# A change to a kernel

A Trainium2 kernel in Tile. Each change is traced through the code before it is run; then its result is given, and at the end why.

## The inputs

From the reference program:

~~~python
D_MODEL = 2048
BATCH = 1
SEQ = 256
DEPTH = 1
ATT_HEADS = 8
ATT_KV_HEADS = 2
HEAD_DIM = 128
IDX_HEADS = 8
IDX_DIM = 64
TOPK_MAX = 256
Q_BLOCK = 128
ROPE_THETA = 10000.0
ATT_SCALE = HEAD_DIM ** -0.5
IDX_SCALE = (IDX_HEADS * IDX_DIM) ** -0.5
HG_HEADS = 8
HG_KEY_DIM = 128
HG_VAL_DIM = 128
HG_CHUNK = 64
N_GROUPS = 4
EXPERTS_PER_GROUP = 8
N_EXPERTS = N_GROUPS * EXPERTS_PER_GROUP
EXPERT_FF = D_MODEL // 4
EPS = 1e-6
IN_SPLITS = (ATT_HEADS * HEAD_DIM, ATT_KV_HEADS * HEAD_DIM, ATT_KV_HEADS * HEAD_DIM,
             IDX_HEADS * IDX_DIM, IDX_DIM, IDX_HEADS,
             HG_HEADS * HG_KEY_DIM, HG_HEADS * HG_KEY_DIM, HG_HEADS * HG_VAL_DIM, HG_HEADS * HG_VAL_DIM,
             D_MODEL, D_MODEL)
IN_WIDTH = sum(IN_SPLITS)
kernel_name = 'hybrid_dsa_hgrn2_hmoe_block'
_first_inputs = setup_inputs
_narrow_inputs = setup_inputs
~~~

The reference program's inputs, by name, type and shape:

~~~text
x: float32 [1, 256, 2048]
c: float32 [1, 2048]
positions: int32 [1, 256]
w_ada: float32 [1, 2048, 12288]
b_ada: float32 [1, 12288]
g_norm1: float32 [1, 2048]
w_in: float32 [1, 2048, 10312]
g_head: float32 [1, 8, 128]
hg_lower_bounds: float32 [2, 1024]
w_attn_up: float32 [1, 1024, 2048]
w_hgrn_up: float32 [1, 1024, 2048]
w_out: float32 [1, 2048, 2048]
g_norm2: float32 [1, 2048]
w_router_group: float32 [1, 2048, 4]
b_router_group: float32 [1, 4]
w_router_expert: float32 [1, 2048, 32]
b_router_expert: float32 [1, 32]
w_exp_gate: float32 [1, 32, 2048, 512]
w_exp_up: float32 [1, 32, 2048, 512]
w_exp_down: float32 [1, 32, 512, 2048]
g_final: float32 [2048]
~~~

## The kernel

This version passes the check below. Parts that the changes do not touch are left out, as marked.

~~~python
from contextlib import ExitStack
import numpy as np
import concourse.bass as bass
from concourse import mybir
F32 = mybir.dt.float32
F32R = mybir.dt.float32r
I32 = mybir.dt.int32
AF = mybir.ActivationFunctionType
OP = mybir.AluOpType
AX = mybir.AxisListType
PSUM = bass.MemoryType.PSUM
D = 2048
S = 256
KT = D // 128
EPS = 1e-6
ATT_SCALE = 128 ** -0.5
IDX_SCALE = 512 ** -0.5
TOPK = 64
NEG = -1.0e30
LOWEST = -3.0e38
TAKEN = -3.3e38
C_HQ, C_HF, C_HI, C_HOG, C_GA, C_GH = 2120, 3144, 4168, 5192, 6216, 8264
N_EXP, CAP, FF = 32, 64, 512
R2 = 7
def _two_pi():
    parts, rest = [], 2 * np.pi
    for _ in range(2):
        m, e = np.frexp(rest)
        p = float(np.ldexp(np.floor(m * 4096), e - 12))
        parts.append(p)
        rest -= p
    return parts + [float(np.float32(rest))]
TWO_PI = _two_pi()
K_ID, K_IOTA, K_KEEP = 0, 128, 192
K_U, K_V, K_SU, K_NC, K_INV, K_CH, K_N = 192, 320, 448, 576, 704, 800, 802
def constants():
    k = np.zeros((128, K_N), np.float32)
# ... lines 38 to 43 left out
    k[:, K_NC:K_NC + 128] = i[None, :] > i[:, None]
    for c0, dim in ((K_INV, 128), (K_INV + 64, 64)):
        k[:, c0:c0 + dim // 2] = np.power(np.float32(10000.0), -np.arange(0, dim, 2, dtype=np.float32) / np.float32(dim))
    k[:, K_IOTA:K_IOTA + 64] = np.arange(64)
    k[:, K_CH] = i < 64
    k[:, K_CH + 1] = i >= 64
    return k
class Block:
    def __init__(self, nc, tc, a, tap=None):
        self.nc, self.tc, self.a = nc, tc, a
        self.tap = tap or (lambda name, ap: None)
        with ExitStack() as ctx:
            self.ctx = ctx
            self.cst = ctx.enter_context(tc.tile_pool(name="cst", bufs=1))
            self.big = ctx.enter_context(tc.tile_pool(name="big", bufs=1))
            self.psum = ctx.enter_context(tc.tile_pool(name="ps", bufs=1, space=PSUM))
            self.n = 0
            self.sec = "a"
            with tc.tile_pool(name="dense", bufs=1, reuse_waits="tile") as self.dn:
                self.prepare()
                self.router_weights()
                self.first_columns()
                self.side = [self.attention(), self.hgrn()]
                self.middle_columns()
                self.merge()
                self.project()
            with tc.tile_pool(name="moe", bufs=1, reuse_waits="tile") as self.moe:
                self.experts()
    def name(self, s):
        self.n += 1
        return f"{self.sec}_{s}{self.n}"
    def t8(self, shape, dt=F32):
        return self.big.tile(shape, dt, name=self.name("t8"), tag="t8", bufs=8)
    def t2(self, shape, dt=F32, tag="t2"):
        return self.dn.tile(shape, dt, name=self.name("t2"), tag=tag, bufs=25)
    def t1(self, shape, dt=F32):
        return self.dn.tile(shape, dt, name=self.name("t1"), tag="t1", bufs=6)
    def sm(self, shape, dt=F32):
        n = int(np.prod(shape[1:]))
        return self.dn.tile(shape, dt, name=self.name("sm"), tag="sm" if n <= 32 else "smm", bufs=40 if n <= 32 else 8)
    def keep(self, shape, dt=F32):
        return self.cst.tile(shape, dt, name=self.name("c"))
    def keepd(self, shape, dt=F32):
        return self.dn.tile(shape, dt, name=self.name("d"))
    def step(self, n=1):
        sec = self.sec
        for _ in range(n):
            while self.side:
                try:
                    next(self.side[0])
                    break
                except StopIteration:
                    self.side.pop(0)
        self.sec = sec
    def acc(self):
        return self.psum.tile([128, 512], F32, name=self.name("acc"), tag="acc", bufs=4)
    def misc(self):
        return self.psum.tile([128, 512], F32, name=self.name("ps"), tag="misc", bufs=3)
    def adabank(self):
        return self.psum.tile([128, 512], F32, name=self.name("ada"), tag="ada", bufs=1)
    def unit(self, src, shape):
        t = self.big.tile(shape, F32, name=self.name("u"), tag="ring", bufs=4)
        self.nc.sync.dma_start(t, src)
        return t
    def rsqrt(self, v, n):
        nc = self.nc
        sh = self.sm([128, 32], I32)
        nc.vector.tensor_scalar(sh[:, :n], v.bitcast(I32), 1, None, op0=OP.logical_shift_right)
        yi = self.sm([128, 32], I32)
        nc.vector.tensor_scalar(yi[:, :n], sh[:, :n], -1.0, float(0x5F3759DF), op0=OP.mult, op1=OP.add)
        y = yi.bitcast(F32)[:, :n]
        t = self.sm([128, 32])
        for _ in range(3):
            if n <= 2:
                for i in range(n):
                    nc.vector.scalar_tensor_tensor(t[:, i:i + 1], y[:, i:i + 1], v[:, i:i + 1], y[:, i:i + 1],
                                                   op0=OP.mult, op1=OP.mult)
            else:
                nc.vector.tensor_mul(t[:, :n], y, y)
                nc.vector.tensor_mul(t[:, :n], t[:, :n], v)
# ... lines 124 to 126 left out
    def mean_eps(self, ss, n):
        v = self.sm([128, 32])
        self.nc.vector.tensor_scalar(v[:, :ss.shape[-1]], ss, 1.0 / n, EPS, op0=OP.mult, op1=OP.add)
        return v[:, :ss.shape[-1]]
    def split_psum(self, ps, hi, lo, scale=1.0):
        nc = self.nc
        nc.scalar.activation(hi, ps, AF.Copy, scale=scale)
        if scale == 1.0:
            nc.vector.tensor_sub(lo, ps, hi.bitcast(F32))
        else:
            nc.vector.scalar_tensor_tensor(lo, ps, scale, hi.bitcast(F32), op0=OP.mult, op1=OP.subtract)
    def split_w(self, raw, n):
        nc = self.nc
        hi = self.dn.tile([128, 2, n], F32R, name=self.name("wr"), tag="wr", bufs=3)
        lo = self.dn.tile([128, 2, n], F32R, name=self.name("wl"), tag="wl", bufs=3)
        nc.scalar.activation(hi, raw, AF.Copy)
        nc.vector.tensor_sub(lo, raw, hi.bitcast(F32))
        return hi, lo
    def product(self, src, nk, c0, n, left, ps):
        nc = self.nc
        v = src.rearrange("(j p) c -> p j c", p=128)
        for u in range(nk // 4):
            raw = self.unit(v[:, 4 * u:4 * u + 4, c0:c0 + n], [128, 4, n])
            for q in range(2):
                hi, lo = self.split_w(raw[:, 2 * q:2 * q + 2, :], n)
                for jj in range(2):
                    j = 4 * u + 2 * q + jj
                    for t in range(2):
                        lr, ll = left(j, t)
                        self.three(ps[t][:, :n], lr, ll, hi[:, jj, :], lo[:, jj, :], j == 0, j == nk - 1)
            self.next_ada()
            self.step()
    def three(self, out, lr, ll, hi, lo, start, stop):
        mm = self.nc.tensor.matmul
        mm(out, lr, hi, start=start, stop=False)
        mm(out, lr, lo, start=False, stop=False)
        mm(out, ll, hi, start=False, stop=stop)
    def prepare(self):
        self.sec = "pre"
        nc, a = self.nc, self.a
        q = nc.gpsimd
        k = self.keep([128, K_KEEP])
        kd = self.keepd([128, K_N - K_KEEP])
        crow = self.dn.tile([16, 128], F32, name="crow")
        nc.sync.dma_start(crow, a["c"].rearrange("o (r f) -> (o r) f", f=128))
        nc.sync.dma_start(k, a["consts"][:, 0:K_KEEP])
        rows = self.dn.tile([128, 128], F32, name="rows")
# ... lines 174 to 177 left out
        for t in range(2):
            x = self.t8([128, D])
            (nc.sync, nc.scalar)[t].dma_start(x, a["x"][0, t * 128:(t + 1) * 128, :])
            self.xt.append(x)
        q.dma_start(kd, a["consts"][:, K_KEEP:])
        grow = self.dn.tile([16, 128], F32, name="grow")
        q.dma_start(grow, a["g_final"].rearrange("(r f) -> r f", f=128))
        self.k = k
        self.ident = k[:, K_ID:K_ID + 128]
        self.U, self.V, self.SU, self.NC = [kd[:, i - K_KEEP:i - K_KEEP + 128] for i in (K_U, K_V, K_SU, K_NC)]
        self.inv = kd[:, K_INV - K_KEEP:K_INV - K_KEEP + 96]
        self.half = kd[:, K_CH - K_KEEP:K_CH - K_KEEP + 2]
        posi = self.keepd([128, 2], I32)
        q.dma_start(posi, a["positions"].rearrange("o (t p) -> (o p) t", p=128))
        self.posi = posi
        ones = self.keep([128, 128])
        nc.vector.memset(ones, 1.0)
        self.ones = ones
        ps = self.misc()
        nc.tensor.transpose(ps[:, :16], crow, self.ident[:16, :16])
        th = self.sm([128, 32])
        nc.scalar.activation(th[:, :16], ps[:, :16], AF.Tanh, scale=0.5)
        ca = self.keepd([128, 16])
        nc.vector.scalar_tensor_tensor(ca, th[:, :16], 1.0, ps[:, :16], op0=OP.add, op1=OP.mult)
        nc.vector.tensor_scalar(ca, ca, 0.5, None, op0=OP.mult)
        self.ca = ca
        self.mod = {n: self.keep([128, 16]) for n in ("sc2", "sh2", "gt1", "gt2")}
        self.ada_i = 0
        cpad = self.keepd([128, 16, 32])
        nc.gpsimd.memset(cpad, 0.0)
        nc.vector.tensor_copy(cpad[:, :, 0], ca)
        self.cpad = cpad
        cols = self.keep([128, 128])
        ps = self.misc()
        nc.tensor.transpose(ps[:, :128], rows, self.ident)
        nc.vector.tensor_copy(cols, ps[:, :128])
        self.cols = cols
        self.bsc = self.keepd([128, 32])
        nc.vector.tensor_scalar(self.bsc[:, :16], cols[:, 16:32], 1.0, None, op0=OP.add)
        nc.vector.tensor_scalar(self.bsc[:, 16:], cols[:, 64:80], 1.0, None, op0=OP.add)
        self.yT = [self.t8([128, 8, 256]) for _ in range(2)]
        s1 = self.sm([128, 2])
        for t in range(2):
            ss = self.sm([128, 4])
            scr = self.misc()
            for c in range(4):
# ... lines 224 to 226 left out
        for t in range(2):
            nc.vector.tensor_scalar(self.xt[t], self.xt[t], r[:, t:t + 1], None, op0=OP.mult)
            for g in range(4):
                ps = self.misc()
                for i in range(4):
                    j = 4 * g + i
                    nc.tensor.transpose(ps[:, i * 128:(i + 1) * 128], self.xt[t][:, j * 128:(j + 1) * 128], self.ident)
                nc.vector.tensor_copy(self.yT[g // 2][:, (g % 2) * 4:(g % 2) * 4 + 4, t * 128:(t + 1) * 128],
                                      ps.rearrange("p (i q) -> p i q", i=4))
        ps = self.misc()
        nc.tensor.transpose(ps[:, :16], grow, self.ident[:16, :16])
        self.gfin = self.keep([128, 16])
        nc.vector.tensor_copy(self.gfin, ps[:, :16])
        lb = []
        for r in range(2):
            x = self.keepd([8, 128])
            q.dma_start(x, a["hg_lower_bounds"][r:r + 1, :].rearrange("o (h d) -> (o h) d", d=128))
            lb.append(x)
        mx = self.t1([8, 128])
        nc.vector.tensor_max(mx, lb[0], lb[1])
        for x in lb:
            nc.vector.tensor_sub(x, x, mx)
            nc.scalar.activation(x, x, AF.Exp)
        nc.vector.tensor_add(mx, lb[0], lb[1])
        nc.vector.reciprocal(mx, mx)
        nc.vector.tensor_mul(mx, mx, lb[0])
        nc.vector.tensor_scalar(lb[0], mx, 0.5, 0.5, op0=OP.mult, op1=OP.add)
        nc.vector.tensor_scalar(lb[1], mx, -0.5, 0.5, op0=OP.mult, op1=OP.add)
        ps = self.misc()
        for i in range(2):
            nc.tensor.transpose(ps[:, 8 * i:8 * i + 8], lb[i], self.ident[:8, :8])
        self.lbc = self.keepd([128, 16])
        nc.vector.tensor_copy(self.lbc, ps[:, 0:16])
    def ada_turn(self, ps):
        nc = self.nc
        part = self.t2([128, 512])
        nc.scalar.activation(part, ps, AF.Copy)
        tp = self.misc()
        for i in range(4):
            nc.tensor.transpose(tp[:, i * 128:(i + 1) * 128], part[:, i * 128:(i + 1) * 128], self.ident)
        return tp.rearrange("p (i c r) -> p i c r", i=4, c=4)
    def next_ada(self):
        if self.ada_i == 64:
            return
        part, j = divmod(self.ada_i, KT)
        self.ada_i += 1
        name, base = (("sc2", 64), ("sh2", 48), ("gt1", 32), ("gt2", 80))[part]
        if j == 0:
            self.ada_ps = self.adabank()
        w = self.unit(self.a["w_ada"][0, j * 128:(j + 1) * 128, 128 * base:128 * base + D], [128, D])
        for c in range(4):
            self.nc.tensor.matmul(self.ada_ps[32 * c:32 * c + 32, :], self.cpad[:, j, :], w[:, 512 * c:512 * c + 512],
                                  start=j == 0, stop=j == KT - 1, skip_group_check=True)
        if j == KT - 1:
            v = self.ada_turn(self.ada_ps)
            add = self.bsc[:, 16:32] if name == "sc2" else self.cols[:, base:base + 16]
            out = self.mod[name].rearrange("p (c i) -> p i c", c=4)
            self.nc.vector.tensor_add(out, v[:, :, :, 0], add.rearrange("p (c i) -> p i c", c=4))
    def first_columns(self):
        self.sec = "first"
        nc, a = self.nc, self.a
        wi = a["w_in"][0].rearrange("(j p) c -> p j c", p=128)
        va = a["w_ada"][0].rearrange("(j p) c -> p j c", p=128)
        self.hr = [self.t8([128, 8, 256], F32R) for _ in range(2)]
        self.hl = [self.t8([128, 8, 256], F32R) for _ in range(2)]
        self.zi = [self.dn.tile([128, 584], F32, name=self.name("zi"), tag="zi", bufs=2) for _ in range(2)]
        cols = [(0, 512), (512, 512), (1024, 512), (1536, 292), (1828, 292), (2120, 512), (2632, 512)]
        z = [[None] * 7 for _ in range(2)]
        bank = {}
        def ada_block(g, u):
            if g == 4:
                return
            if u == 0:
                bank[g] = self.adabank()
            ps = bank[g]
            q, b = divmod(u, 2)
            w = self.unit(va[:, 4 * q:4 * q + 4, (D, 0)[b] + 512 * g:(D, 0)[b] + 512 * g + 512], [128, 4, 512])
            for i in range(4):
                j = 4 * q + i
                r = 64 * b + 32 * (i % 2)
                nc.tensor.matmul(ps[r:r + 32, :], self.cpad[:, j, :], w[:, i, :], start=j < 2, stop=j >= KT - 2,
                                 skip_group_check=True)
        for u in range(8):
            ada_block(0, u)
        for g in range(4):
            ps = bank[g]
            v = self.ada_turn(ps)[:, :, :, 0]
            G = self.sm([128, 4, 2])
            e = self.sm([128, 4, 4])
            nc.vector.tensor_copy(e, v)
            nc.vector.tensor_add(G[:, :, 0], e[:, :, 0], e[:, :, 1])
            nc.vector.tensor_add(G[:, :, 1], e[:, :, 2], e[:, :, 3])
            nc.vector.tensor_add(G[:, :, 0], G[:, :, 0], self.bsc[:, 4 * g:4 * g + 4])
            nc.vector.tensor_mul(G[:, :, 0], G[:, :, 0], self.cols[:, 96 + 4 * g:100 + 4 * g])
            nc.vector.tensor_add(G[:, :, 1], G[:, :, 1], self.cols[:, 4 * g:4 * g + 4])
            for i in range(4):
                j = 4 * g + i
                h = self.t1([128, 256])
                hr, hl = self.hr[j // 8][:, j % 8, :], self.hl[j // 8][:, j % 8, :]
                nc.vector.tensor_scalar(h, self.yT[j // 8][:, j % 8, :], G[:, i, 0:1], G[:, i, 1:2], op0=OP.mult, op1=OP.add)
                nc.scalar.activation(hr, h, AF.Copy)
                nc.vector.tensor_sub(hl, h, hr.bitcast(F32))
            for c, (c0, n) in enumerate(cols):
                acc = [self.acc(), self.acc()]
                raw = self.unit(wi[:, 4 * g:4 * g + 4, c0:c0 + n], [128, 4, n])
                for q in range(2):
                    hi, lo = self.split_w(raw[:, 2 * q:2 * q + 2, :], n)
                    for jj in range(2):
                        i = 2 * q + jj
                        for t in range(2):
                            lr, ll = self.left_h(4 * g + i, t)
                            self.three(acc[t][:, :n], lr, ll, hi[:, jj, :], lo[:, jj, :], i == 0, i == 3)
                for t in range(2):
                    if g == 0:
                        if n == 512:
                            z[t][c] = self.t2([128, 512])
                        else:
                            z[t][c] = self.zi[t][:, c0 - 1536:c0 - 1536 + n]
                        nc.scalar.activation(z[t][c], acc[t][:, :n], AF.Copy)
                    else:
                        nc.vector.tensor_add(z[t][c], z[t][c], acc[t][:, :n])
                        if g == 3 and c >= 5:
                            self.gate2(z[t][c], z[t][c], self.t2([128, 512]))
                ada_block(g + 1, c)
                if c == 6:
                    ada_block(g + 1, 7)
        self.zq = [z[t][0:2] for t in range(2)]
        self.zkv = [z[t][2] for t in range(2)]
        self.ziq = [self.zi[t][:, 0:512] for t in range(2)]
        self.zik = [self.zi[t][:, 512:584] for t in range(2)]
        self.sq = [z[t][5:7] for t in range(2)]
    def left_h(self, j, t):
        s = slice(t * 128, (t + 1) * 128)
        return self.hr[j // 8][:, j % 8, s], self.hl[j // 8][:, j % 8, s]
    def rope_tables(self):
        self.sec = "rt"
        nc = self.nc
        self.cos, self.sin = [], []
        for t in range(2):
            pf = self.sm([128, 1])
            nc.vector.tensor_copy(pf, self.posi[:, t:t + 1])
            ang = self.t1([128, 96])
            nc.vector.tensor_scalar(ang, self.inv, pf, None, op0=OP.mult)
# ... lines 370 to 373 left out
            nc.vector.tensor_copy(nf, ni)
            for part in TWO_PI:
                nc.vector.scalar_tensor_tensor(ang, nf, -part, ang, op0=OP.mult, op1=OP.add)
            nc.vector.tensor_scalar(ang, ang, float(np.float32(np.pi)), -float(np.float32(np.pi)), op0=OP.min, op1=OP.max)
            sin = self.keepd([128, 96])
# ... lines 379 to 382 left out
            nc.scalar.activation(cos, nf, AF.Sin)
            self.cos.append(cos)
            self.sin.append(sin)
    def rope(self, z, heads, half, t, c0):
        nc = self.nc
        n = heads * 2 * half
        v = z.rearrange("p (h two d) -> p h two d", two=2, d=half)
        tc_ = self.t2([128, n])
        ts_ = self.t2([128, n])
        vc = tc_.rearrange("p (h two d) -> p h two d", two=2, d=half)
        vs = ts_.rearrange("p (h two d) -> p h two d", two=2, d=half)
        cos = self.cos[t][:, c0:c0 + half]
        sin = self.sin[t][:, c0:c0 + half]
        b = [128, heads, 2, half]
        nc.vector.tensor_mul(vc, v, cos[:, None, None, :].to_broadcast(b))
        nc.vector.tensor_mul(vs, v, sin[:, None, None, :].to_broadcast(b))
        nc.vector.tensor_sub(v[:, :, 0, :], vc[:, :, 0, :], vs[:, :, 1, :])
        nc.vector.tensor_add(v[:, :, 1, :], vc[:, :, 1, :], vs[:, :, 0, :])
    def attention(self):
        self.sec = "att"
        nc = self.nc
        self.rope_tables()
        self.sec = "att"
# ... lines 406 to 413 left out
        self.sec = "att"
# ... lines 415 to 476 left out
        for t in range(2):
            nk = 128 * (t + 1)
            for g in range(2):
                z = self.zq[t][g]
                self.rope(z, 4, 64, t, 0)
                ps = self.misc()
                for i in range(4):
                    nc.tensor.transpose(ps[:, i * 128:(i + 1) * 128], z[:, i * 128:(i + 1) * 128], self.ident)
                qT = self.t2([128, 512])
                nc.scalar.activation(qT, ps, AF.Copy)
                P = []
                for i2 in range(2):
# ... lines 489 to 492 left out
                    for i in range(2):
                        nc.tensor.matmul(v[:, i, :], qT[:, (2 * i2 + i) * 128:(2 * i2 + i + 1) * 128], kT[:, g, :nk],
                                         start=True, stop=True)
                    L = self.t2([128, 2, 256])
                    for i in range(2):
                        nc.vector.scalar_tensor_tensor(L[:, i, :nk], v[:, i, :], float(np.float32(ATT_SCALE)), bias[t],
                                                       op0=OP.mult, op1=OP.add)
                    mx = self.sm([128, 2])
                    nc.vector.tensor_reduce(mx, L[:, :, :nk], axis=AX.X, op=OP.max, negate=True)
                    sm = self.sm([128, 2])
                    for i in range(2):
                        nc.scalar.activation(L[:, i, :nk], L[:, i, :nk], AF.Exp, bias=mx[:, i:i + 1], accum_out=sm[:, i:i + 1])
                    nc.vector.reciprocal(sm, sm)
                    for i in range(2):
                        nc.vector.tensor_scalar(L[:, i, :nk], L[:, i, :nk], sm[:, i:i + 1], None, op0=OP.mult)
                    P.append(L)
                yield
                self.sec = "att"
                out = self.misc()
                for b in range(t + 1):
                    ps = self.misc()
                    for i in range(4):
                        nc.tensor.transpose(ps[:, i * 128:(i + 1) * 128], P[i // 2][:, i % 2, b * 128:(b + 1) * 128], self.ident)
                    pT = self.t2([128, 512])
                    nc.scalar.activation(pT, ps, AF.Copy)
                    nc.tensor.matmul(out, self.zkv[b][:, 256 + g * 128:256 + (g + 1) * 128], pT, start=b == 0, stop=b == t)
                s = slice(t * 128, (t + 1) * 128)
                self.split_psum(out.rearrange("p (h q) -> p h q", h=4), self.yaT[0][:, 4 * g:4 * g + 4, s],
                                self.yaT[1][:, 4 * g:4 * g + 4, s])
                yield
                self.sec = "att"
        self.tap("yaT", self.yaT[0].bitcast(F32))
    def dense_columns(self, c0):
        ps = [self.acc(), self.acc()]
        self.product(self.a["w_in"][0], KT, c0, 512, self.left_h, ps)
        return ps
    def gate2(self, dst, ps, tmp):
        self.nc.scalar.activation(tmp, ps, AF.Tanh, scale=0.5)
        self.nc.vector.scalar_tensor_tensor(dst, tmp, 1.0, ps, op0=OP.add, op1=OP.mult)
    def middle_columns(self):
        self.sec = "hcol"
        nc, a = self.nc, self.a
        self.og = [[None] * 2 for _ in range(2)]
        self.f = [[None] * 2 for _ in range(2)]
        self.v = [[None] * 2 for _ in range(2)]
        for hh in range(2):
            AB = []
            for i in range(2):
                ps = self.misc()
                self.spread(self.lbc[:, 8 * i + 4 * hh:8 * i + 4 * hh + 4], ps)
                x = self.t2([128, 512])
                nc.scalar.activation(x, ps, AF.Copy)
                AB.append(x)
            A, B = AB
            ps = self.dense_columns(C_HF + 512 * hh)
            for t in range(2):
                f = self.t2([128, 512])
                nc.scalar.activation(f, ps[t], AF.Tanh, scale=0.5)
                nc.vector.tensor_mul(f, f, B)
                nc.vector.tensor_add(f, f, A)
                self.f[t][hh] = f
            ps = self.dense_columns(C_HI + 512 * hh)
            for t in range(2):
                v = self.t2([128, 512])
                nc.scalar.activation(v, ps[t], AF.Copy)
                self.v[t][hh] = v
        self.hog_columns()
        self.gates()
        while self.side:
            self.step()
    def hog_columns(self):
        self.sec = "hog"
        nc, a = self.nc, self.a
        for hh in range(2):
            g = self.t2([128, 512])
            gh = a["g_head"].rearrange("o h v -> o (h v)")[:, hh * 512:(hh + 1) * 512]
            nc.gpsimd.dma_start(g, gh.to_broadcast([128, 512]))
            nc.vector.tensor_scalar(g, g, 0.5, None, op0=OP.mult)
            ps = self.dense_columns(C_HOG + 512 * hh)
            for t in range(2):
                o = self.t2([128, 512])
                self.gate2(o, ps[t], o)
                nc.vector.tensor_mul(o, o, g)
                self.og[t][hh] = o
    def heads(self, x):
        return x.rearrange("p (h d) -> p h d", d=128)
    def hgrn(self):
# ... lines 580 to 584 left out
        for i in range(2):
            m = self.t2([128, 4, 128])
            nc.gpsimd.memset(m, 0.0)
            attm.append(m)
        self.yhT = [self.t8([128, 8, 256], F32R) for _ in range(2)]
        state = [None, None]
        late = []
        for hh in range(2):
            for t in range(2):
                while self.v[t][hh] is None:
                    yield
                self.sec = "hgrn"
                f, sq, v = self.f[t][hh], self.sq[t][hh], self.v[t][hh]
                lf = self.t2([128, 512])
                nc.scalar.activation(lf, f, AF.Ln)
                nc.vector.tensor_scalar(f, f, -1.0, 1.0, op0=OP.mult, op1=OP.add)
                cum, rest, last = self.misc(), self.misc(), self.misc()
                mm(cum, self.U, lf, start=True, stop=True)
                mm(rest, self.V, lf, start=True, stop=True)
                for h in range(4):
                    mm(last[:, 2 * h:2 * h + 2], lf[:, h * 128:(h + 1) * 128], self.half, start=True, stop=True)
                qd, kd, ke = self.t2([128, 512]), self.t2([128, 512]), self.t2([128, 512])
                dec = self.sm([128, 4, 2])
                nc.scalar.activation(qd, cum, AF.Exp)
                nc.scalar.activation(kd, cum, AF.Exp, scale=-1.0)
                nc.scalar.activation(ke, rest, AF.Exp)
                nc.scalar.activation(dec, last[:, 0:8].rearrange("p (h c) -> p h c", c=2), AF.Exp)
                nc.vector.scalar_tensor_tensor(qd, qd, 0.5, sq, op0=OP.mult, op1=OP.mult)
                nc.vector.tensor_mul(kd, kd, f)
                nc.vector.tensor_mul(ke, ke, f)
                yield
                self.sec = "hgrn"
                T = []
# ... lines 618 to 668 left out
        for t, hh, on, r in late:
# ... lines 670 to 681 left out
        self.tap("yhT", self.yhT[0].bitcast(F32))
    def spread(self, col, ps):
        nc = self.nc
        dg = self.t2([128, 512])
        for i in range(4):
            nc.vector.tensor_scalar(dg[:, i * 128:(i + 1) * 128], self.ident, col[:, i:i + 1], None, op0=OP.mult)
        nc.tensor.matmul(ps, self.ones, dg, start=True, stop=True)
    def gates(self):
        self.sec = "gate"
        self.sig = [[None] * 8 for _ in range(2)]
        for c in range(8):
            ps = self.dense_columns(C_GA + 512 * c)
            for t in range(2):
                g = self.t2([128, 512])
                self.nc.scalar.activation(g, ps[t], AF.Tanh, scale=0.5)
                self.sig[t][c] = g
    def left_of(self, pair):
        def left(j, t):
            s = slice(t * 128, (t + 1) * 128)
            return pair[0][:, j, s], pair[1][:, j, s]
        return left
    def left_m(self, j, t):
        s = slice(t * 128, (t + 1) * 128)
        return self.mT[j // 8][0][:, j % 8, s], self.mT[j // 8][1][:, j % 8, s]
    def merge(self):
        self.sec = "up"
        nc, a = self.nc, self.a
        self.sec = "up"
        self.mT = [[self.t8([128, 8, 256], F32R) for _ in range(2)] for _ in range(2)]
        for c in range(4):
            for k, (w, left) in enumerate((("w_attn_up", self.yaT), ("w_hgrn_up", self.yhT))):
                ps = [self.acc(), self.acc()]
                self.product(a[w][0], 8, 512 * c, 512, self.left_of(left), ps)
                for t in range(2):
                    m = self.sig[t][4 * k + c]
                    nc.vector.scalar_tensor_tensor(m, m, 1.0, ps[t], op0=OP.add, op1=OP.mult)
            for t in range(2):
                m = self.sig[t][c]
                nc.vector.tensor_add(m, m, self.sig[t][4 + c])
                ps = self.misc()
                for i in range(4):
                    nc.tensor.transpose(ps[:, i * 128:(i + 1) * 128], m[:, i * 128:(i + 1) * 128], self.ident)
                s = slice(t * 128, (t + 1) * 128)
                g, j = c // 2, 4 * (c % 2)
                self.split_psum(self.heads(ps), self.mT[g][0][:, j:j + 4, s], self.mT[g][1][:, j:j + 4, s], scale=0.5)
    def router_weights(self):
        nc, a = self.nc, self.a
        q = nc.gpsimd
        wr = self.keepd([128, KT, 36])
        q.dma_start(wr[:, :, 0:4], a["w_router_group"][0].rearrange("(j p) e -> p j e", p=128))
        q.dma_start(wr[:, :, 4:36], a["w_router_expert"][0].rearrange("(j p) e -> p j e", p=128))
        br = self.keepd([128, 36])
        q.dma_start(br[:, 0:4], a["b_router_group"].to_broadcast([128, 4]))
        q.dma_start(br[:, 4:36], a["b_router_expert"].to_broadcast([128, 32]))
        self.wr, self.br = wr, br
        self.rev = self.keepd([128, 8])
        nc.vector.tensor_scalar(self.rev, self.k[:, K_IOTA:K_IOTA + 8], -1.0, 8.0, op0=OP.mult, op1=OP.add)
    def router_bias(self):
        nc = self.nc
        sh2, G2 = self.mod["sh2"], self.mod["sc2"]
        nc.vector.tensor_mul(G2, G2, self.cols[:, 112:128])
        tr = self.sm([128, 36])
        nc.vector.tensor_scalar(tr, self.wr[:, 0, :], sh2[:, 0:1], None, op0=OP.mult)
        for j in range(1, KT):
            nc.vector.scalar_tensor_tensor(tr, self.wr[:, j, :], sh2[:, j:j + 1], tr, op0=OP.mult, op1=OP.add)
        ps = self.misc()
        nc.tensor.matmul(ps[:, 0:36], self.ones, tr, start=True, stop=True)
        nc.vector.tensor_add(self.br, self.br, ps[:, 0:36])
        nc.vector.tensor_mul(self.wr, self.wr, G2[:, :, None].to_broadcast([128, KT, 36]))
    def project(self):
        self.sec = "out"
        nc, a = self.nc, self.a
        self.router_bias()
        self.x2 = [self.t8([128, D]) for _ in range(2)]
        self.gt2 = self.t8([128, D])
        ss = [self.sm([128, 4]) for _ in range(2)]
        rt = self.misc()
        for c in range(4):
            s = slice(512 * c, 512 * c + 512)
            gp = self.misc()
            self.spread(self.mod["gt1"][:, 4 * c:4 * c + 4], gp)
            gt = self.t2([128, 512])
            nc.scalar.activation(gt, gp, AF.Copy)
            gp = self.misc()
            self.spread(self.mod["gt2"][:, 4 * c:4 * c + 4], gp)
            nc.scalar.activation(self.gt2[:, s], gp, AF.Copy)
            ps = [self.acc(), self.acc()]
            self.product(a["w_out"][0], KT, 512 * c, 512, self.left_m, ps)
            x2 = []
            for t in range(2):
                x = self.t2([128, 512])
                nc.gpsimd.dma_start(x, a["x"][0, t * 128:(t + 1) * 128, s])
                x2.append(self.x2[t][:, s])
                nc.vector.tensor_mul(x2[t], ps[t], gt)
                nc.vector.tensor_add(x2[t], x2[t], x)
                scr = self.t2([128, 512])
                nc.scalar.activation(scr, x2[t], AF.Square, accum_out=ss[t][:, c:c + 1])
            for t in range(2):
                tp = self.misc()
                for i in range(4):
                    nc.tensor.transpose(tp[:, i * 128:(i + 1) * 128], x2[t][:, i * 128:(i + 1) * 128], self.ident)
                xT = self.t2([128, 512])
                if t:
                    nc.vector.tensor_copy(xT, tp)
                else:
                    nc.scalar.activation(xT, tp, AF.Copy)
                for i in range(4):
                    nc.tensor.matmul(rt[:, 64 * t:64 * t + 36], xT[:, i * 128:(i + 1) * 128], self.wr[:, 4 * c + i, :],
                                     start=c == 0 and i == 0 and t == 0, stop=c == 3 and i == 3, skip_group_check=True)
        rstd = self.keep([128, 2])
        v = self.sm([128, 2])
        for t in range(2):
            nc.vector.tensor_reduce(v[:, t:t + 1], ss[t], axis=AX.X, op=OP.add)
        r = self.rsqrt(self.mean_eps(v, D), 2)
        nc.vector.tensor_copy(rstd, r)
        self.rstd = rstd
        self.route(rt)
    def route(self, rt):
        self.sec = "route"
        nc = self.nc
        V = nc.vector
        T = lambda n, m: self.sm([128, n, m])
        g, e = T(2, 4), T(8, 8)
        for t in range(2):
            for out, c0, n in ((e[:, 4 * t:4 * t + 4, :].rearrange("p g e -> p (g e)"), 4, 32), (g[:, t, :], 0, 4)):
                V.scalar_tensor_tensor(out, rt[:, 64 * t + c0:64 * t + c0 + n], self.rstd[:, t:t + 1], self.br[:, c0:c0 + n],
                                       op0=OP.mult, op1=OP.add)
        self.tap("g", g)
        self.tap("e", e)
        def first(v, r, n):
            mx, eq, m = T(r, 1), T(r, n), T(r, 1)
            V.tensor_reduce(mx, v, axis=AX.X, op=OP.max)
            V.tensor_tensor(eq, v, mx.to_broadcast([128, r, n]), op=OP.is_equal)
            V.tensor_mul(eq, eq, self.rev[:, None, 0:n].to_broadcast([128, r, n]))
            V.tensor_reduce(m, eq, axis=AX.X, op=OP.max)
            V.tensor_tensor(eq, eq, m.to_broadcast([128, r, n]), op=OP.is_equal)
            return mx, eq
        m1, o1 = first(e, 8, 8)
        gmax, og = first(g, 2, 4)
        e2 = T(8, 8)
        V.scalar_tensor_tensor(e2, o1, LOWEST, e, op0=OP.mult, op1=OP.add)
# ... lines 823 to 860 left out
        ps = self.misc()
# ... lines 862 to 868 left out
    def room(self, shape):
        tag, pool = self.ring_order[self.ring_i % len(self.ring_order)]
        self.ring_i += 1
        bufs = {"ring": 4, "t8": 8, "ring2": R2}[tag]
        return pool.tile(shape, F32, name=self.name("u"), tag=tag, bufs=bufs)
    def slot(self, src, shape):
        t = self.room(shape)
        self.nc.sync.dma_start(t, src)
        return t
    def mt(self, shape, tag, bufs):
        return self.moe.tile(shape, F32, name=self.name(tag), tag=tag, bufs=bufs)
    def experts(self):
        self.sec = "moe"
        nc, a = self.nc, self.a
        V = nc.vector
# ... lines 884 to 887 left out
        gt2 = self.gt2
# ... lines 889 to 892 left out
        for g4 in range(N_EXP // 4):
            P = []
# ... lines 895 to 960 left out
    def overflow(self, wg, wu, wd, gt2):
        nc, tc = self.nc, self.tc
        V = nc.vector
        mm = nc.tensor.matmul
        n = nc.values_load(self.flag[0:1, 0:1], min_val=0, max_val=2 * S)
        with tc.If(n > 0):
            P = []
# ... lines 968 to 1011 left out
    def gather(self, P, xg, upto, room=None):
        nc = self.nc
        while len(xg) < upto:
            j = len(xg)
            ps = self.misc()
            for t in range(2):
                nc.tensor.matmul(ps[:, 0:256], self.x2[t][:, j * 128:(j + 1) * 128], P[t], start=t == 0, stop=t == 1)
            x = room[j] if room else self.mt([128, 256], "xg", 22)
            nc.scalar.activation(x, ps[:, 0:256], AF.Identity, scale=self.mod["sc2"][:, j:j + 1], bias=self.mod["sh2"][:, j:j + 1])
            xg.append(x)
        return xg
    def rows_of(self, col):
        dg = self.mt([128, 512], "ys", 4)
        for i in range(4):
            self.nc.vector.tensor_scalar(dg[:, i * 128:(i + 1) * 128], self.ident, col[:, i:i + 1], None, op0=OP.mult)
        ps = self.acc()
        self.nc.tensor.matmul(ps, self.ones, dg, start=True, stop=True)
        return ps
    def prepare_finish(self):
        nc = self.nc
        self.zg = [self.t8([128, D]) for _ in range(2)]
        self.ring_i, self.ring_order = 0, [("ring", self.big)] * 4 + [("ring2", self.moe)] * R2
        self.ss = [self.mt([128, 4], "ss", 2) for _ in range(2)]
        self.gf = []
        for c in range(4):
            ps = self.rows_of(self.gfin[:, 4 * c:4 * c + 4])
            for i in range(2):
                x = self.mt([128, 256], "xg", 22)
                nc.scalar.activation(x, ps[:, 256 * i:256 * i + 256], AF.Copy)
                self.gf.append(x)
    def scale_columns(self, c):
        nc = self.nc
        for t in range(2):
            z = self.z[t][:, 512 * c:512 * c + 512]
            scr = self.mt([128, 512], "ys", 4)
            nc.scalar.activation(scr, z, AF.Square, accum_out=self.ss[t][:, c:c + 1])
            for i in range(2):
                s = slice(512 * c + 256 * i, 512 * c + 256 * i + 256)
                nc.vector.tensor_mul(self.zg[t][:, s], self.z[t][:, s], self.gf[2 * c + i])
    def finish(self):
        self.sec = "fin"
        nc, a = self.nc, self.a
        V = nc.vector
# ... lines 1055 to 1057 left out
        self.sm = lambda shape, dt=F32: self.moe.tile(shape, dt, name=self.name("sm"), tag="sm", bufs=8)
# ... lines 1059 to 1065 left out
def body(nc, tc, a, tap=None):
    Block(nc, tc, a, tap)
_INS = ["x", "c", "positions", "w_ada", "b_ada", "g_norm1", "w_in", "g_head", "hg_lower_bounds", "w_attn_up", "w_hgrn_up",
        "w_out", "g_norm2", "w_router_group", "b_router_group", "w_router_expert", "b_router_expert",
        "w_exp_gate", "w_exp_up", "w_exp_down", "g_final"]
def kernel(**inputs):
# ... lines 1072 to 1077 left out
    a = {n: nc.dram_tensor(n, v.shape, mybir.dt.from_np(v.dtype), kind="ExternalInput").ap() for n, v in arrays.items()}
    a["out"] = nc.dram_tensor("out", (1, S, D), F32, kind="ExternalOutput").ap()
# ... lines 1080 to 1084 left out
~~~

## The check

Each version is built for the chip and then run in the instruction-level simulator with its race detector on. The run must end, and the outputs must be finite and agree with the reference within bounds. A version can fail by a data race, a semaphore race, a deadlock, NaN or inf, wrong values, a read of memory that it has not written, or a refusal by the build. The simulator fills memory that was never written with NaN and refuses most reads of bytes that still belong to an earlier tile. Tile gives a tile its slot at its first write; tiles of one tag take their slots in the order in which the code first writes them, while other ready work may be reordered; a deadlock over slots is found when the kernel is built.

## Change 1, to the kernel above

~~~diff
--- before.py
+++ after.py
@@ -22,6 +22,8 @@
 C_HQ, C_HF, C_HI, C_HOG, C_GA, C_GH = 2120, 3144, 4168, 5192, 6216, 8264
 N_EXP, CAP, FF = 32, 64, 512
 R2 = 7
+ADA_SKIP = 6
+FIRST_STEPS = 2
 def _two_pi():
     parts, rest = [], 2 * np.pi
     for _ in range(2):
@@ -62,8 +64,8 @@
             with tc.tile_pool(name="dense", bufs=1, reuse_waits="tile") as self.dn:
                 self.prepare()
                 self.router_weights()
+                self.side = [self.attention(), self.hgrn()]
                 self.first_columns()
-                self.side = [self.attention(), self.hgrn()]
                 self.middle_columns()
                 self.merge()
                 self.project()
@@ -202,7 +204,7 @@
         nc.vector.tensor_scalar(ca, ca, 0.5, None, op0=OP.mult)
         self.ca = ca
         self.mod = {n: self.keep([128, 16]) for n in ("sc2", "sh2", "gt1", "gt2")}
-        self.ada_i = 0
+        self.ada_i, self.ada_call, self.ada_acc = 0, 0, [None, None]
         cpad = self.keepd([128, 16, 32])
         nc.gpsimd.memset(cpad, 0.0)
         nc.vector.tensor_copy(cpad[:, :, 0], ca)
@@ -237,10 +239,13 @@
         nc.tensor.transpose(ps[:, :16], grow, self.ident[:16, :16])
         self.gfin = self.keep([128, 16])
         nc.vector.tensor_copy(self.gfin, ps[:, :16])
+    def lower_bounds(self):
+        self.sec = "lb"
+        nc, a = self.nc, self.a
         lb = []
         for r in range(2):
             x = self.keepd([8, 128])
-            q.dma_start(x, a["hg_lower_bounds"][r:r + 1, :].rearrange("o (h d) -> (o h) d", d=128))
+            nc.gpsimd.dma_start(x, a["hg_lower_bounds"][r:r + 1, :].rearrange("o (h d) -> (o h) d", d=128))
             lb.append(x)
         mx = self.t1([8, 128])
         nc.vector.tensor_max(mx, lb[0], lb[1])
@@ -257,31 +262,44 @@
             nc.tensor.transpose(ps[:, 8 * i:8 * i + 8], lb[i], self.ident[:8, :8])
         self.lbc = self.keepd([128, 16])
         nc.vector.tensor_copy(self.lbc, ps[:, 0:16])
-    def ada_turn(self, ps):
-        nc = self.nc
-        part = self.t2([128, 512])
-        nc.scalar.activation(part, ps, AF.Copy)
-        tp = self.misc()
+    def ada_columns(self, part, rhs):
+        n = rhs.shape[-1]
+        ps = self.misc()
         for i in range(4):
-            nc.tensor.transpose(tp[:, i * 128:(i + 1) * 128], part[:, i * 128:(i + 1) * 128], self.ident)
-        return tp.rearrange("p (i c r) -> p i c r", i=4, c=4)
+            self.nc.tensor.matmul(ps[:, n * i:n * i + n], part[:, i * 128:(i + 1) * 128], rhs, start=True, stop=True)
+        return ps[:, 0:4 * n].rearrange("p (i r) -> p i r", r=n)
     def next_ada(self):
-        if self.ada_i == 64:
+        self.ada_call += 1
+        if self.ada_i == 64 or self.ada_call % ADA_SKIP == 0:
             return
-        part, j = divmod(self.ada_i, KT)
+        nc = self.nc
+        pair, i = divmod(self.ada_i, 8)
         self.ada_i += 1
+        q, on_dve = divmod(i, 2)
+        part, c = divmod(2 * pair + on_dve, 4)
         name, base = (("sc2", 64), ("sh2", 48), ("gt1", 32), ("gt2", 80))[part]
-        if j == 0:
-            self.ada_ps = self.adabank()
-        w = self.unit(self.a["w_ada"][0, j * 128:(j + 1) * 128, 128 * base:128 * base + D], [128, D])
-        for c in range(4):
-            self.nc.tensor.matmul(self.ada_ps[32 * c:32 * c + 32, :], self.cpad[:, j, :], w[:, 512 * c:512 * c + 512],
-                                  start=j == 0, stop=j == KT - 1, skip_group_check=True)
-        if j == KT - 1:
-            v = self.ada_turn(self.ada_ps)
+        c0 = 128 * base + 512 * c
+        w = self.unit(self.a["w_ada"][0].rearrange("(j p) c -> p j c", p=128)[:, 4 * q:4 * q + 4, c0:c0 + 512], [128, 4, 512])
+        if q == 0:
+            self.ada_acc[on_dve] = self.t2([128, 512]) if on_dve else self.adabank()
+        acc = self.ada_acc[on_dve]
+        for i in range(4):
+            j = 4 * q + i
+            if not on_dve:
+                nc.tensor.matmul(acc[32 * i:32 * i + 32, :], self.cpad[:, j, :], w[:, i, :], start=q == 0, stop=q == 3,
+                                 skip_group_check=True)
+            elif j == 0:
+                nc.vector.tensor_scalar(acc, w[:, i, :], self.ca[:, j:j + 1], None, op0=OP.mult)
+            else:
+                nc.vector.scalar_tensor_tensor(acc, w[:, i, :], self.ca[:, j:j + 1], acc, op0=OP.mult, op1=OP.add)
+        if q == 3:
+            if not on_dve:
+                ps, acc = acc, self.t2([128, 512])
+                nc.scalar.activation(acc, ps, AF.Copy)
+            v = self.ada_columns(acc, self.ones[:, 0:1])[:, :, 0]
+            f = slice(4 * c, 4 * c + 4)
             add = self.bsc[:, 16:32] if name == "sc2" else self.cols[:, base:base + 16]
-            out = self.mod[name].rearrange("p (c i) -> p i c", c=4)
-            self.nc.vector.tensor_add(out, v[:, :, :, 0], add.rearrange("p (c i) -> p i c", c=4))
+            nc.vector.tensor_add(self.mod[name][:, f], v, add[:, f])
     def first_columns(self):
         self.sec = "first"
         nc, a = self.nc, self.a
@@ -290,8 +308,12 @@
         self.hr = [self.t8([128, 8, 256], F32R) for _ in range(2)]
         self.hl = [self.t8([128, 8, 256], F32R) for _ in range(2)]
         self.zi = [self.dn.tile([128, 584], F32, name=self.name("zi"), tag="zi", bufs=2) for _ in range(2)]
-        cols = [(0, 512), (512, 512), (1024, 512), (1536, 292), (1828, 292), (2120, 512), (2632, 512)]
-        z = [[None] * 7 for _ in range(2)]
+        cols = [(0, 512), (512, 512), (1024, 512), (1536, 292), (1828, 292), (2120, 512), (2632, 512),
+                (C_HF, 512), (C_HI, 512)]
+        z = [[None] * 9 for _ in range(2)]
+        self.og = [[None] * 2 for _ in range(2)]
+        self.f = [[None] * 2 for _ in range(2)]
+        self.v = [[None] * 2 for _ in range(2)]
         bank = {}
         def ada_block(g, u):
             if g == 4:
@@ -309,16 +331,22 @@
         for u in range(8):
             ada_block(0, u)
         for g in range(4):
+            if g == 3:
+                        self.zq = [z[t][0:2] for t in range(2)]
+                        self.zkv = [z[t][2] for t in range(2)]
+                        self.ziq = [self.zi[t][:, 0:512] for t in range(2)]
+                        self.zik = [self.zi[t][:, 512:584] for t in range(2)]
+                        self.sq = [z[t][5:7] for t in range(2)]
+                        for t in range(2):
+                            self.v[t][0] = z[t][8]
             ps = bank[g]
-            v = self.ada_turn(ps)[:, :, :, 0]
+            part = self.t2([128, 512])
+            nc.scalar.activation(part, ps, AF.Copy)
+            v = self.ada_columns(part, self.half)
             G = self.sm([128, 4, 2])
-            e = self.sm([128, 4, 4])
-            nc.vector.tensor_copy(e, v)
-            nc.vector.tensor_add(G[:, :, 0], e[:, :, 0], e[:, :, 1])
-            nc.vector.tensor_add(G[:, :, 1], e[:, :, 2], e[:, :, 3])
-            nc.vector.tensor_add(G[:, :, 0], G[:, :, 0], self.bsc[:, 4 * g:4 * g + 4])
+            nc.vector.tensor_add(G[:, :, 0], v[:, :, 0], self.bsc[:, 4 * g:4 * g + 4])
             nc.vector.tensor_mul(G[:, :, 0], G[:, :, 0], self.cols[:, 96 + 4 * g:100 + 4 * g])
-            nc.vector.tensor_add(G[:, :, 1], G[:, :, 1], self.cols[:, 4 * g:4 * g + 4])
+            nc.vector.tensor_add(G[:, :, 1], v[:, :, 1], self.cols[:, 4 * g:4 * g + 4])
             for i in range(4):
                 j = 4 * g + i
                 h = self.t1([128, 256])
@@ -345,16 +373,32 @@
                         nc.scalar.activation(z[t][c], acc[t][:, :n], AF.Copy)
                     else:
                         nc.vector.tensor_add(z[t][c], z[t][c], acc[t][:, :n])
-                        if g == 3 and c >= 5:
+                        if g == 3 and 5 <= c <= 6:
                             self.gate2(z[t][c], z[t][c], self.t2([128, 512]))
-                ada_block(g + 1, c)
-                if c == 6:
-                    ada_block(g + 1, 7)
-        self.zq = [z[t][0:2] for t in range(2)]
-        self.zkv = [z[t][2] for t in range(2)]
-        self.ziq = [self.zi[t][:, 0:512] for t in range(2)]
-        self.zik = [self.zi[t][:, 512:584] for t in range(2)]
-        self.sq = [z[t][5:7] for t in range(2)]
+                if c < 8:
+                    ada_block(g + 1, c)
+                if g == 3 and c > 4:
+                    self.step(FIRST_STEPS)
+                if g == 1 and c == 0:
+                    self.lower_bounds()
+                if g == 3 and c == 7:
+                    self.forget(0, [z[t][c] for t in range(2)])
+    def forget(self, hh, z):
+        nc = self.nc
+        AB = []
+        for i in range(2):
+            ps = self.misc()
+            self.spread(self.lbc[:, 8 * i + 4 * hh:8 * i + 4 * hh + 4], ps)
+            x = self.t2([128, 512])
+            nc.scalar.activation(x, ps, AF.Copy)
+            AB.append(x)
+        A, B = AB
+        for t in range(2):
+            f = self.t2([128, 512])
+            nc.scalar.activation(f, z[t], AF.Tanh, scale=0.5)
+            nc.vector.tensor_mul(f, f, B)
+            nc.vector.tensor_add(f, f, A)
+            self.f[t][hh] = f
     def left_h(self, j, t):
         s = slice(t * 128, (t + 1) * 128)
         return self.hr[j // 8][:, j % 8, s], self.hl[j // 8][:, j % 8, s]
@@ -532,30 +576,12 @@
     def middle_columns(self):
         self.sec = "hcol"
         nc, a = self.nc, self.a
-        self.og = [[None] * 2 for _ in range(2)]
-        self.f = [[None] * 2 for _ in range(2)]
-        self.v = [[None] * 2 for _ in range(2)]
-        for hh in range(2):
-            AB = []
-            for i in range(2):
-                ps = self.misc()
-                self.spread(self.lbc[:, 8 * i + 4 * hh:8 * i + 4 * hh + 4], ps)
-                x = self.t2([128, 512])
-                nc.scalar.activation(x, ps, AF.Copy)
-                AB.append(x)
-            A, B = AB
-            ps = self.dense_columns(C_HF + 512 * hh)
-            for t in range(2):
-                f = self.t2([128, 512])
-                nc.scalar.activation(f, ps[t], AF.Tanh, scale=0.5)
-                nc.vector.tensor_mul(f, f, B)
-                nc.vector.tensor_add(f, f, A)
-                self.f[t][hh] = f
-            ps = self.dense_columns(C_HI + 512 * hh)
-            for t in range(2):
-                v = self.t2([128, 512])
-                nc.scalar.activation(v, ps[t], AF.Copy)
-                self.v[t][hh] = v
+        self.forget(1, self.dense_columns(C_HF + 512))
+        ps = self.dense_columns(C_HI + 512)
+        for t in range(2):
+            v = self.t2([128, 512])
+            nc.scalar.activation(v, ps[t], AF.Copy)
+            self.v[t][1] = v
         self.hog_columns()
         self.gates()
         while self.side:
~~~

### Trace

1. The hunks in order.
   - Constants: `ADA_SKIP = 6` and `FIRST_STEPS = 2` are new.
   - `__init__`: `self.side` is filled before `first_columns`.
   - `prepare`: `ada_call` and `ada_acc` are added, and the lower-bound code becomes `lower_bounds` (t1, misc, `lbc`).
   - `ada_turn` is replaced by `ada_columns`, four matmuls into a misc bank.
   - `next_ada`: a new unit order, every sixth call returns, and odd units accumulate on VectorE into a t2 tile.
   - `first_columns`: nine column blocks, `zq` to `sq` and `v[t][0]` bound at `g == 3`, steps inside the loop, `forget(0, ...)`.
   - `middle_columns`: only the second half of HF and HI remains.

2. Is the generator move safe? Calling `attention()` or `hgrn()` runs none of its body until `next`. The first `self.step` is at g = 3, c = 5. `zq`, `zkv`, `ziq`, `zik` and `sq` are bound at the top of g = 3. The blocks c = 0 to 4 have received their last `tensor_add` by then, so attention reads finished sums.

3. Could hgrn start on half-built inputs? `v[t][0] = z[t][8]` is bound before its g = 3 sum, which looks early. hgrn is `side[1]` and runs only after attention raises StopIteration. Steps at c = 5, 6 and 7 total 6, while the printed attention loop alone has 2 × 2 × 2 = 8 yields. At c = 8 the step comes after the last add, and `forget` has filled `f[t][0]` at c = 7. This closes.

4. `ada_columns` in `first_columns`. `r = 64 * b + 32 * (i % 2)` puts the scale half (b = 0, column offset D) on partitions 0 to 63 and the shift half on 64 to 127. `half` is `i < 64` and `i >= 64`, so `v[:, :, 0]` is scale and `v[:, :, 1]` is shift. Within each 32-row group only row 0 is nonzero, because `cpad[:, :, 0]` alone holds `ca`. The sum equals the old two adds. The matmuls write PSUM columns n·i to n·i+n with start=True each. A later start clears only bits of a finished group, not data, as the Trainium skill's PSUM page states.

5. PSUM for the ada bank (bufs=1). In `first_columns`, blocks u = 0 to 7 are issued at c = 0 to 7 (`if c < 8`), so all eight run. The previous bank's only reader is the ScalarE copy at the top of the g iteration, and g = 3 returns at `g == 4`. In `next_ada`, the even units write quadrants `32 * i`, each started at q = 0 and stopped at q = 3. All 128 rows are therefore written before the copy, and the ones column sums them. The Vector path reads SBUF `w` and `self.ca` and writes SBUF, which is legal.

6. `lower_bounds` at g = 1, c = 0. It uses `nc.gpsimd` in place of `q`, writes `lb`, then `lbc`. The first reader is `spread(self.lbc...)` in `forget` at g = 3, c = 7, later in code. `ones`, which both `spread` and `ada_columns` use, comes from `prepare`. This closes.

7. t2 slots, 25 of them. The z blocks with n = 512 are c = 0, 1, 2, 5, 6, 7, 8, which makes 14 tiles against 10 before. `forget` adds a dg, A, B and two f, and the attention tiles partly sit in left-out lines. The total cannot be formed from printed lines, so some risk of a slot deadlock stays open.

8. t8 slots, 8 of them: x 2, yT 2, hr 2, hl 2. Attention's and hgrn's outputs take the next ones. x is last read in `prepare`, and yT is last read by the h computation at the top of g = 3, before any step. No cycle appears here.

9. How many ada units are done when `project` starts? Each `product` call makes nk // 4 calls of `next_ada`.
   - Middle: HF 4, HI 4, hog 2 × 4 = 8, gates 8 × 4 = 32, total 48.
   - Merge: 4 × 2 × 2 = 16.
   - Total: 64 calls.

   The old code had 56 + 16 = 72 calls for 64 units, which suffices. `first_columns` has its own matmul loop and never calls `next_ada`. Calls 6, 12, ..., 60 return, which is 10 of them, so `ada_i` = 54. The left-out parts of attention and hgrn were not needed for the old count.

10. Which outputs does 54 cover? Pair p covers blocks 2p and 2p+1 with 8 units. Pairs 0 and 1 fill sc2, 2 and 3 fill sh2, 4 and 5 fill gt1. That is 48 units, so `router_bias` and the gt1 spreads are covered. Pair 6 holds gt2 c = 0 and 1 and has had 6 units, i = 0 to 5, that is q = 0 to 2. The write `nc.vector.tensor_add(self.mod[name][:, f], v, add[:, f])` needs q = 3, i = 6, which is unit 54, the next one.

11. Does `project` read gt2 before that? At c = 0 it runs `self.spread(self.mod["gt2"][:, 4 * c:4 * c + 4], gp)` before `self.product(a["w_out"]...)`. Call 65, the one that would write gt2[:, 0:4], sits inside that product. So `spread` takes `col[:, i:i+1]` from a `keep` tile that nothing has written.

12. Later trips. In c = 0, calls 65 to 68 with 66 skipped do units 54, 55 and 56, so gt2[:, 4:8] is ready for c = 1. In c = 1, calls 69 to 72 with 72 skipped do units 57 to 59. At c = 2, gt2[:, 8:12] needs unit 62 and is unwritten. c = 3 needs unit 63, and calls 73 to 76 reach only 63 done, units 60 to 62, so it is unwritten too. Three of four blocks are read early.

13. Can anything order the read after the write? Dependencies follow the traced order, and the writes come later in code, so they can only wait on the read. The `mod` tiles are single-use in `cst`, written only by the add in `next_ada`. The bytes are unwritten on every schedule.

14. Weighing. The t2 pressure of step 7 is possible but unproven. The read of `mod["gt2"]` at `project` c = 0 is certain and depends only on printed counts. It should be met as a read of never-written memory. If that is not flagged as such, it would carry NaN through the ones matmul into `self.gt2`.

Verdict before the run: it reads memory that it has not written, or goes out of bounds (chance of passing: 4 in 100).

### Result

The version read memory that it had not written, or went out of bounds.

~~~text
RuntimeError: Attempt to read data for sbuf tensor pre_c13_97 (id: 20) accessed memory that's uninitialized
~~~

## Trying a fix

Steps 10 and 11 found this fault. In `pre_c13_97`, `pre_c13` is likely the thirteenth name in `prepare`, `mod["gt2"]`. `ADA_SKIP = 6` left 54 units. Each block's `spread` must follow its `product`; moving it keeps the skip and the earlier slot order.

~~~diff
--- before.py
+++ after.py
@@ -789,9 +789,9 @@
             gt = self.t2([128, 512])
             nc.scalar.activation(gt, gp, AF.Copy)
+            ps = [self.acc(), self.acc()]
+            self.product(a["w_out"][0], KT, 512 * c, 512, self.left_m, ps)
             gp = self.misc()
             self.spread(self.mod["gt2"][:, 4 * c:4 * c + 4], gp)
             nc.scalar.activation(self.gt2[:, s], gp, AF.Copy)
-            ps = [self.acc(), self.acc()]
-            self.product(a["w_out"][0], KT, 512 * c, 512, self.left_m, ps)
             x2 = []
             for t in range(2):
~~~

After the four products, 68, 72, 76 and 80 calls have completed 57, 60, 64 and 64 units. The four gt2 blocks need 55, 56, 63 and 64, so each is written before its spread. The move adds no tile: `rt` holds one misc bank and two rotate. Slot order before `project` is unchanged. The main risk is a later fault that this read hid, in left-out lines or in the final values. Chance of passing: 86 in 100.

The patched version passed the check.

The run confirms that the first read is gone and nothing hidden behind it fails; the patched version was not run on a chip. The patch cures the fault and keeps the skip. "Each block's `spread` must follow its `product`" is false for blocks 1 and 3, whose writes are complete before their own products; only blocks 0 and 2 needed the move. "left 54 units" means 54 done. By count, untested, `ADA_SKIP = 8` also suffices. `pre_c13` leans on left-out lines.

## Why change 1 failed

The rule comes from the program order in the code and the check's refusal of unwritten bytes: Tile's dependencies follow the traced order, so a read traced before the first write of its bytes has nothing to wait for. The kernel before the change had the same spread lines, protected by 72 calls for 64 units with none skipped.

On a chip, by the code, the change would copy stale SBUF bytes into `self.gt2` for blocks 0 and 2 and never refresh them.

The trace in hindsight. Steps 9 to 11 decided it and hold.

Step 12 is false at "reach only 63 done, units 60 to 62, so it is unwritten too": calls 73 to 76 contain no multiple of 6 and do units 60 to 63, so all 64 are done and block 3 is written before c = 3. "Three of four blocks are read early" should be two, c = 0 and c = 2. Step 7 is false at "adds a dg": `forget` calls `spread` twice and takes two. Step 13 is false at "written only by the add in `next_ada`" for one tile: `router_bias` also writes `mod["sc2"]` with `nc.vector.tensor_mul(G2, G2, self.cols[:, 112:128])`. For gt2 it holds.

The failing version got past the build, and the patched version passed, so step 7's doubt about a slot deadlock is settled for both. Step 7 leaned on left-out lines of attention and hgrn; step 3 needed only the printed yields.

To carry over. When a change makes background work skip some of its turns, count the turns finished before each reader of each output block, in program order, and compare them with the turn that writes that block.
